# A change to a kernel

A Trainium2 kernel in raw Bass. Each change is traced through the code before it is run; then its result is given, and at the end why.

## The inputs

From the reference program:

~~~python
D_MODEL = 1024
BATCH = 1
SEQ = 256
DEPTH = 2
GRID_W = 64
CTX_LEN = 256
N_EVEN = (DEPTH + 1) // 2
N_ODD = DEPTH // 2
N_MOD = 6
FNET_GROUPS = 4
FNET_GROUP_DIM = 128
FNET_WIDTH = FNET_GROUPS * FNET_GROUP_DIM
NA_HEADS = 8
NA_HEAD_DIM = 64
NA_WIDTH = NA_HEADS * NA_HEAD_DIM
NA_KH_MAX = 8
NA_KW = 16
EVEN_IN_WIDTH = FNET_WIDTH + 3 * NA_WIDTH
EVEN_MIX_WIDTH = FNET_WIDTH + NA_WIDTH
GQA_Q_HEADS = 12
GQA_KV_HEADS = 3
GQA_HEAD_DIM = 64
GQA_Q_WIDTH = GQA_Q_HEADS * GQA_HEAD_DIM
GQA_KV_WIDTH = GQA_KV_HEADS * GQA_HEAD_DIM
Q_BLOCK = 128
ROPE_THETA = 10000.0
S5_GROUPS = 16
S5_GROUP_DIM = 16
S5_WIDTH = S5_GROUPS * S5_GROUP_DIM
S5_STATE = 64
S5_DT_MIN = 0.001
S5_DT_MAX = 0.1
ODD_IN_WIDTH = GQA_Q_WIDTH + 2 * GQA_KV_WIDTH + S5_WIDTH
ODD_MIX_WIDTH = GQA_Q_WIDTH + S5_WIDTH
D_FF_DENSE = 2816
N_EXPERTS = 8
TOP_K = 2
D_FF_EXPERT = 3584
EPS = 1e-6
NEG_INF = -1e30
kernel_name = 'hybrid_fourier_natten_gqa_s5_moe_dit'
~~~

The reference program's inputs, by name, type and shape:

~~~text
x: float32 [1, 256, 1024]
c: float32 [1, 1024]
ctx: float32 [1, 256, 1024]
c_ctx: float32 [1024]
ev_mod_w: float32 [1, 1024, 6144]
ev_mod_b: float32 [1, 6144]
ev_norm_mix: float32 [1, 1024]
ev_norm_ffn: float32 [1, 1024]
ev_w_in: float32 [1, 1024, 2048]
ev_q_gain: float32 [1, 64]
ev_k_gain: float32 [1, 64]
ev_rpb: float32 [1, 8, 15, 31]
ev_w_out: float32 [1, 1024, 1024]
ev_ffn_w1: float32 [1, 1024, 2816]
ev_ffn_w3: float32 [1, 1024, 2816]
ev_ffn_w2: float32 [1, 2816, 1024]
od_mod_w: float32 [1, 1024, 6144]
od_mod_b: float32 [1, 6144]
od_norm_mix: float32 [1, 1024]
od_norm_ffn: float32 [1, 1024]
od_w_in: float32 [1, 1024, 1408]
od_q_gain: float32 [1, 64]
od_k_gain: float32 [1, 64]
od_s5_a_re: float32 [1, 2, 16, 64]
od_s5_a_im: float32 [1, 2, 16, 64]
od_s5_log_step: float32 [1, 2, 16]
od_s5_b_re: float32 [1, 2, 16, 64, 16]
od_s5_b_im: float32 [1, 2, 16, 64, 16]
od_s5_c_re: float32 [1, 2, 16, 16, 64]
od_s5_c_im: float32 [1, 2, 16, 16, 64]
od_s5_d: float32 [1, 256]
od_s5_glu_w: float32 [1, 256, 256]
od_s5_glu_b: float32 [1, 256]
od_w_out: float32 [1, 1024, 1024]
od_router_w: float32 [1, 1024, 8]
od_router_b: float32 [1, 8]
od_exp_w1: float32 [1, 8, 1024, 3584]
od_exp_w3: float32 [1, 8, 1024, 3584]
od_exp_w2: float32 [1, 8, 3584, 1024]
~~~

## The kernel

This version passes the check below. Parts that the changes do not touch are left out, as marked.

~~~python
from contextlib import ExitStack
import numpy as np
import concourse.bass as bass
from concourse import mybir
F32 = mybir.dt.float32
F32R = mybir.dt.float32r
I32 = mybir.dt.int32
ALU = mybir.AluOpType
ACT = mybir.ActivationFunctionType
AX = mybir.AxisListType.X
P = 128
D = 1024
DC = D // P
SEQ = CTX = 256
GRID_W = 64
LAT_TILES, TILES = SEQ // P, (SEQ + CTX) // P
TOK = SEQ + CTX
HD = 64
NA_HEADS, NA_KW, NA_DR = 8, 16, 15
ROWS = SEQ // GRID_W
QH, KVH = 12, 3
S5_GROUPS, S5_DIM, S5_STATE = 16, 16, 64
PAIRS = S5_GROUPS // 2
UNITS = 2 * PAIRS
FF = 2816
FC = FF // P
NE, FE = 8, 3584
EC = FE // P
EPS = 1e-6
# ... lines 30 to 35 stand in the diff
S_OUT_O = S_IN_O + 4
S_MOE = S_OUT_O + 2
W13_SLOTS, W2_SLOTS = EC // 2, EC // 4
GATHER_AT = 8
E_UNITS = 2 * (W13_SLOTS + W2_SLOTS)
AHEAD = 3
F_UNITS = 2 * (UP_SLOTS + DOWN_SLOTS)
PASSES = ((0, 0), (0, 1), (1, 0))
RES_FFN = 8 * len(FG)
C_ID, C_REV, C_TRI, C_ONE, C_IOTA, C_MASK, C_COS, C_SIN = 0, 128, 256, 384, 512, 640, 704, 832
C_ALL = 960
V_COND, V_NORM, V_MODB, V_ARE, V_AIM, V_STEP, V_D, V_GLUB = 0, 16, 48, 144, 160, 176, 192, 194
V_HEAD, V_RB, V_RW, V_ALL = 196, 452, 460, 524
H_EQ, H_EK, H_OQ, H_OK = range(4)
M_SH1, M_SC1, M_G1, M_SH2, M_SC2, M_G2 = range(0, 48, 8)
S_R, S_PW = 21, 22
ROUND = 12582912.0
LN2_PARTS = (0.693359375, float(np.log(2) - 0.693359375))
TURN_PARTS = (6.28125, 0.0019340515136718750, float(2 * np.pi - 6.28125 - 0.0019340515136718750))
def constants():
    c = np.zeros((P, C_ALL), np.float32)
    i = np.arange(P)
# ... lines 58 to 62 left out
    q, k = (i % GRID_W)[:, None], np.arange(GRID_W)[None, :]
    start = np.clip(q - NA_KW // 2, 0, GRID_W - NA_KW)
    c[:, C_MASK:C_MASK + GRID_W] = np.where((k >= start) & (k < start + NA_KW), 0.0, -1e30)
    freq = 10000.0 ** (-np.arange(HD // 4, dtype=np.float32) / np.float32(HD // 4))
    for t in range(LAT_TILES):
        tok = t * P + i
        ang = np.concatenate([(tok // GRID_W)[:, None].astype(np.float32) * freq,
                              (tok % GRID_W)[:, None].astype(np.float32) * freq], 1).astype(np.float32)
        cos, sin = np.cos(ang), np.sin(ang)
        c[:, C_COS + t * HD:C_COS + (t + 1) * HD] = np.repeat(cos, 2, 1)
        c[:, C_SIN + t * HD:C_SIN + (t + 1) * HD] = np.stack([-sin, sin], 2).reshape(P, HD)
    return c
def dft_constants():
    n = np.arange(SEQ)
    ang = 2 * np.pi * ((n[:, None] * n[None, :]) % SEQ) / SEQ
    tok = np.concatenate([np.cos(ang), np.sin(ang)], 1).reshape(2, P, 2 * SEQ).transpose(1, 0, 2)
    n = np.arange(P)
    ang = 2 * np.pi * ((n[:, None] * n[None, :]) % P) / P
    ch = np.concatenate([np.cos(ang), -np.sin(ang)], 1) / np.sqrt(SEQ * P)
    return np.concatenate([tok.reshape(P, 4 * SEQ), ch], 1).astype(np.float32)
def build(nc, a, out):
    ctx = ExitStack()
    with ctx:
        def sb(name, shape, dt=F32):
            return ctx.enter_context(nc.sbuf_tensor(name, shape, dt))
        def sem(name):
            return ctx.enter_context(nc.semaphore(name))
        bank = [ctx.enter_context(nc.psum_tensor(f"bank{i}", [P, 512], F32)) for i in range(8)]
        with nc.sbuf_tensor("ring", [P, HALVES, HALF], F32) as ring:
            pass
        with nc.sbuf_tensor("rest", [P, HALVES, HALF], F32R) as rest:
            pass
        sb("held_ring", [P, HALVES, HALF])
        with nc.sbuf_tensor("rows", [P, 6 * D], F32) as rows:
            pass
        WR = sb("WR", [P, HALVES, HALF], F32R)
        X = sb("X", [P, TILES, D])
        with ExitStack() as mixing:
            def mix(name, shape, dt=F32):
                return mixing.enter_context(nc.sbuf_tensor(name, shape, dt))
            S = mix("S", [P, 6656])
            HT = mix("HT", [P, 4096])
            B = mix("B", [P, FC * TOK])
        with ExitStack() as dense:
            def ffn(name, shape, dt=F32):
                return dense.enter_context(nc.sbuf_tensor(name, shape, dt))
            GF = ffn("GF", [P, 2, D])
# ... lines 110 to 112 left out
            with nc.sbuf_tensor("gTr", [P, 2, max(FG), TOK], F32R) as gTr:
                pass
            xnf = ffn("xnf", [P, TILES, D])
        with ExitStack() as moe:
            def exp(name, shape, dt=F32):
                return moe.enter_context(nc.sbuf_tensor(name, shape, dt))
# ... lines 119 to 137 left out
        hT = HT[:, :].rearrange("p (c t) -> p c t", c=DC)
        xn = B[:, 0:TILES * D].rearrange("p (t d) -> p t d", t=TILES)
        hn = B[:, 0:4 * TOK * 4].rearrange("p (n t c) -> p n t c", n=4, t=TILES)
        oT = B[:, 2048:2048 + DC * TOK].rearrange("p (c t) -> p c t", c=DC)
        G = S[:, 0:2 * D].rearrange("p (s d) -> p s d", s=2)
# ... lines 143 to 171 left out
        lo = [S[:, 1024 + 256 * i:1280 + 256 * i].rearrange("p (u n) -> p u n", u=UNITS) for i in range(2)]
# ... lines 173 to 181 left out
        pick = B[:, 2048:4352].rearrange("p (t e s) -> p t e s", t=2, e=NE + 1)
        gTall = B[:, 4352:6400].rearrange("p (e t) -> p e t", e=NE)
        gpick = B[:, 6400:8448].rearrange("p (t e s) -> p t e s", t=2, e=NE)
# ... lines 185 to 188 left out
        half_landed = [sem(f"half{i}_landed") for i in range(HALVES)]
# ... lines 190 to 216 left out
        y5_ready, y5_gelu, glu_landed, glu_psum, glu_sig, ssm_ready = (
            sem("y5_ready"), sem("y5_gelu"), sem("glu_landed"), sem("glu_psum"), sem("glu_sig"), sem("ssm_ready"))
        logits, top_gap, top_exp, sel_ready, ranks, flag_ready = (
            sem("logits"), sem("top_gap"), sem("top_exp"), sem("sel_ready"), sem("ranks"), sem("flag_ready"))
        pick_ready, gpick_turned, gta_act, gta_dve = (
            sem("pick_ready"), sem("gpick_turned"), sem("gta_act"), sem("gta_dve"))
        e_gather, xf_act, xf_dve, xe_hi, xe_lo, e_silu, e_gated, e_turned, heT_hi, heT_lo = (
            sem("e_gather"), sem("xf_act"), sem("xf_dve"), sem("xe_hi"), sem("xe_lo"), sem("e_silu"),
            sem("e_gated"), sem("e_turned"), sem("heT_hi"), sem("heT_lo"))
        y_act, y_dve, e_scatter, e_added, gte_ready = (
            sem("y_act"), sem("y_dve"), sem("e_scatter"), sem("e_added"), sem("gte_ready"))
        final_ready, halves_reused = sem("final_ready"), sem("halves_reused")
        out_done = sem("out_done")
        block = ctx.enter_context(nc.Block())
        def part(i, h, n=HALF):
            return (WR if i == 0 else rest)[:, h % HALVES, 0:n]
        def slot(i):
# ... lines 234 to 240 stand in the diff
                F_SLOTS.append(("up", n))
                F_ORDER += [("up", n, m) for m in range(2)]
            for d in range(2):
                F_SLOTS.append(("down", q, d))
                F_ORDER += [("down", q, d, kh) for kh in range(2)]
        def read(i):
            if i < S_IN_E:
                return mod_psum, i + 1
            if i < S_MOD[1]:
                return in_psum, 4 * (i - S_IN_E + 1)
            if i < S_OUT_E:
                return mod_psum, 12 + i - S_MOD[1] + 1
            if i < S_FFN:
                return res_psum, 4 * (i - S_OUT_E + 1)
            if i < S_IN_O:
                return unit_done, 2 * (i - S_FFN + 1)
# ... lines 257 to 263 stand in the diff
            what = F_ORDER[g]
            return HALF if what[0] == "up" else FG[what[1]] // 2 * 512
        MOD_FILL = []
        for n in range(12):
            cuts = (0, 4, 8) if n < 4 else (0, 3, 6, 8)
            MOD_FILL += [(n, range(x, y)) for x, y in zip(cuts, cuts[1:])]
        NORMS = [(0, M_SH1, M_SC1, 4, 0), (0, M_SH2, M_SC2, 4, 8),
                 (1, M_SH1, M_SC1, 4, 8 + RES_FFN), (1, M_SH2, M_SC2, 2, 12 + RES_FFN)]
        def XN(q):
            return xnf if q == 1 else xn
        GATES = [(0, M_G1, 2), (0, M_G2, 2), (1, M_G1, 1), (1, M_G2, 1)]
        qT, kT = hT[:, 0:4], hT[:, 4:8]
        def even_jobs():
            jobs = []
            for h in range(NA_HEADS):
                rows = slice(64 * (h % 2), 64 * (h % 2) + HD)
                for t in range(2):
                    jobs.append((qT[rows, h // 2, t * P:(t + 1) * P], kT[rows, h // 2, :], TOK,
                                 [hn[:, 3, k, h * HD:(h + 1) * HD] for k in range(4)], h % 2, h, 0))
            for h in range(NA_HEADS):
                rows = slice(64 * (h % 2), 64 * (h % 2) + HD)
                for t in range(2, 4):
                    jobs.append((qT[rows, h // 2, t * P:(t + 1) * P], kT[rows, h // 2, SEQ:], CTX,
                                 [hn[:, 3, 2 + k, h * HD:(h + 1) * HD] for k in range(2)], h % 2, h, 1))
            return jobs
        EVEN_JOBS = even_jobs()
        ODD_JOBS = [(qTo[64 * (h % 2):64 * (h % 2) + HD, h // 2, t * P:(t + 1) * P],
                     kTo[64 * (h % 2):64 * (h % 2) + HD, h // 4, :], TOK,
                     [vn[:, k, (h // 4) * HD:(h // 4 + 1) * HD] for k in range(4)], h % 2, h, 0)
                    for h in range(QH) for t in range(2)]
# ... lines 294 to 351 stand in the diff
                        sp.wait_ge(*read(S_MOE - RING + u // 2))
                    expert_half(0, NE * rnd, u, rnd > 0)
                with sp.Fori(0, NE - 1) as e:
                    for u in range(HALVES, E_UNITS):
                        expert_half(e, e + NE * rnd, u, True)
                    for u in range(HALVES):
                        expert_half(e + 1, e + 1 + NE * rnd, u, True)
                for u in range(HALVES, E_UNITS):
                    expert_half(NE - 1, NE - 1 + NE * rnd, u, True)
            expert_weights(0)
            sp.wait_ge(flag_ready, 1)
            crowded = sp.value_load(flag[0:1, 0:1], min_val=0, max_val=1)
            with sp.If(crowded > 0):
                expert_weights(1)
            for t in range(LAT_TILES):
                sp.wait_ge(final_ready, 2 * (t + 1))
                sp.dma_start(out[0, t * P:(t + 1) * P, :], X[:, t, :]).then_inc(out_done, 16)
            sp.wait_ge(out_done, 16 * LAT_TILES)
        @block.tensor
        def _(pe):
            def modulation():
                pe.wait_ge(cond_ready, 1)
                pe.wait_ge(cst_landed, 16)
                for n in range(13):
                    if n < 12:
# ... lines 377 to 379 left out
                        w = slot(n).rearrange("p (k n) -> p k n", k=DC)
# ... lines 381 to 392 left out
            def modulation_part(n, chunks):
                if chunks[0] == 0:
                    if n == 0:
                        pe.wait_ge(four_o, 8)
                    wait_slot(pe, S_MOD[1] + n)
                    pe.wait_ge(mod_row, 12 + n)
                w = slot(S_MOD[1] + n).rearrange("p (k n) -> p k n", k=DC)
# ... lines 400 to 408 left out
            def norm_turn(q):
                tiles = NORMS[q][3]
                pe.wait_ge(xn_ready, sum(NORMS[i][3] for i in range(q + 1)))
# ... lines 412 to 423 left out
            def w_in_even():
                wait_ht(0)
                for j in range(16):
                    n, t = divmod(j, 4)
                    if t == 0:
                        wait_slot(pe, S_IN_E + n)
# ... lines 430 to 434 left out
                    w = slot(S_IN_E + n).rearrange("p (k n) -> p k n", k=DC)
                    for c in range(DC):
                        mm = pe.matmul(bank[4 + j % 4][:, :], hT[:, c, t * P:(t + 1) * P], w[:, c, :],
                                       start=(c == 0), stop=(c == DC - 1))
                    mm.then_inc(in_psum, 1)
            def qk_turn_even():
                for j in range(8):
                    n, c = divmod(j, 4)
# ... lines 443 to 450 left out
            def fourier():
# ... lines 452 to 454 left out
                for u in range(9):
                    if u < 8:
                        s, g = divmod(u, 4)
# ... lines 458 to 504 left out
            def gate_rows(q):
                layer, m, streams = GATES[q]
                k = 2 * sum(GATES[i][2] for i in range(q))
# ... lines 508 to 520 left out
            def w_out(slot0, tiles, oTv, r0):
                for half in range(2):
                    wait_slot(pe, slot0 + half)
                    w = slot(slot0 + half).rearrange("p (k n) -> p k n", k=DC)
                    for t in range(tiles):
                        r = r0 + half * tiles + t
# ... lines 527 to 532 left out
            def dense_swiglu(r0):
                for u, what in enumerate(F_ORDER):
                    pe.wait_ge(split_lo, u + 1)
                    if what[0] == "up":
                        n, m = what[1:]
                        w = [part(i, 2 * S_FFN + u).rearrange("p (k n) -> p k n", k=DC) for i in range(2)]
# ... lines 539 to 542 left out
                        if u and F_ORDER[u - 1][0] == "down":
                            q = F_ORDER[u - 1][1]
                            pe.wait_ge(res_gated, r0 + 8 * (q + 1))
                        for f in range(2):
                            for c in range(DC):
                                if u == 0 and f == 0:
                                    pe.wait_ge(ht_lo, c + 1)
                                for x, (i, j) in enumerate(PASSES):
# ... lines 551 to 553 left out
                    else:
                        q, d, kh = what[1:]
                        k0, ks = sum(FG[:q]), FG[q] // 2
                        w = [part(i, 2 * S_FFN + u, ks * 512).rearrange("p (k n) -> p k n", k=ks) for i in range(2)]
                        if kh == 0:
                            if d == 0 and q:
                                pe.wait_ge(res_gated, r0 + 8 * q - 4)
                            if d == 1:
                                pe.wait_ge(g_full, k0 + FG[q])
                        for k in range(ks):
                            c = ks * kh + k
                            if d == 0:
                                pe.wait_ge(g_lo, k0 + c + 1)
                            for t in range(TILES):
                                for x, (i, j) in enumerate(PASSES):
                                    mm = pe.matmul(bank[t + (4 if d == 0 else 0)][:, :],
                                                   gTr[:, i, c, t * P:(t + 1) * P], w[j][:, k, :],
                                                   start=(c == 0 and x == 0), stop=(c == FG[q] - 1 and x == 2))
# ... lines 572 to 576 left out
            fourier()
            pe.wait_ge(qk_act, 4)
            pe.wait_ge(qk_dve, 4)
            attention(EVEN_JOBS, 0)
            modulation_turn()
            gate_rows(0)
            pe.wait_ge(o_ready, len(EVEN_JOBS) // 2)
            pe.wait_ge(four_o, 8)
            w_out(S_OUT_E, 4, oT, 0)
            norm_turn(1)
            gate_rows(1)
            dense_swiglu(8)
            def w_in_odd():
                wait_ht(2)
                for i, (n, t) in enumerate(IN_JOBS):
                    if t == 0:
                        wait_slot(pe, S_IN_O + n)
# ... lines 594 to 602 stand in the diff
                for jj in range(10):
                    j = 8 + jj
                    if jj == 0:
                        pe.wait_ge(head_ready, 12)
                    if jj == 3:
                        pe.wait_ge(head_ready, 16)
                    if jj == 6:
                        pe.wait_ge(in_copied, 16)
                    pe.wait_ge(qk_act if j % 2 == 0 else qk_dve, j // 2)
                    for t in range(4):
                        o = bank[j % 2][:, t * P:(t + 1) * P]
                        if jj < 3:
                            mm = pe.transpose(o, qn[:, t % 2, (2 * jj + t // 2) * P:(2 * jj + t // 2 + 1) * P], ident)
                        elif jj < 6:
                            mm = pe.transpose(o, kn[:, t, jj - 3, :, :].rearrange("p b d -> p (b d)"), ident)
                        elif jj < 8:
                            mm = pe.transpose(o, un[:, (t + 2) % 4, (jj - 6) * P:(jj - 5) * P], ident)
# ... lines 620 to 623 left out
            def s5():
# ... lines 625 to 636 left out
                for k in range(UNITS + 1):
                    if k < UNITS:
                        j, d = divmod(k, 2)
# ... lines 640 to 646 left out
                    if k >= 1:
                        j, d = divmod(k - 1, 2)
                        r, u = 32 * (j % 4), PAIRS * d + j
                        pe.wait_ge(s5_s, k)
                        for i, c in enumerate((C5[0], C5neg, C5[1], C5[1])):
# ... lines 652 to 670 left out
            w_out(S_OUT_O, 2, oTo, 8 + RES_FFN)
# ... lines 672 to 674 left out
            for t in range(2):
                for c in range(DC):
                    mm = pe.matmul(bank[2][:, 8 * t:8 * t + 8], hT[:, c, t * P:(t + 1) * P],
# ... lines 678 to 682 left out
            for o, parts in ((0, [(tri, 0)]), (8, [(one, 0), (tri, 1)]), (16, [(one, 0), (one, 1)])):
                for k, (m, t) in enumerate(parts):
                    mm = pe.matmul(bank[3][:, o:o + 8], m, sel[:, 8 * t:8 * t + 8], start=(k == 0),
                                   stop=(k == len(parts) - 1))
            mm.then_inc(ranks, 1)
            def gather(e, n):
                pe.wait_ge(e_added, 4 * n + 1)
                for h in range(2):
                    for j in range(4):
                        c = 4 * h + j
                        for t in range(2):
                            mm = pe.matmul(bank[6 + h][:, j * P:(j + 1) * P], xn[:, t, c * P:(c + 1) * P],
                                           pick[:, t, bass.ds(e, 1), :].rearrange("p o s -> p (o s)"),
                                           start=(t == 0), stop=(t == 1))
                    mm.then_inc(e_gather, 1)
            def turn_hidden(n, m):
                pe.wait_ge(e_gated, 2 + W13_SLOTS * n + m + 1)
                pe.wait_ge(heT_lo, W13_SLOTS * n + m + 1)
# ... lines 701 to 703 left out
            def expert(e, rnd):
                n = e + NE * rnd
                g = F_UNITS + E_UNITS * n
                pe.wait_ge(xe_lo, n + 1 + rnd)
                for u in range(E_UNITS):
                    pe.wait_ge(split_lo, g + u + 1)
                    w = [part(i, 2 * S_MOE + u) for i in range(2)]
                    if u < 2 * W13_SLOTS:
                        m, kh = divmod(u, 2)
                        if kh == 0:
                            pe.wait_ge(e_gated, W13_SLOTS * n + m + 1)
                        for k in range(4):
                            for x, (i, j) in enumerate(PASSES):
# ... lines 717 to 723 left out
                    else:
                        v = u - 2 * W13_SLOTS
                        pe.wait_ge(heT_lo, 2 + W13_SLOTS * n + v + 1)
                        for k in range(2):
                            c = 2 * v + k
                            for h in range(2):
                                for x, (i, j) in enumerate(PASSES):
                                    mm = pe.matmul(bank[4 + h][:, :], heTr[:, i, c, :],
                                                   w[j][:, D * k + 512 * h:D * k + 512 * h + 512],
                                                   start=(c == 0 and x == 0), stop=(c == EC - 1 and x == 2))
                        mm.then_inc(unit_done, 1)
                        if v == 0:
                            turn_hidden(n, W13_SLOTS - 1)
# ... lines 737 to 741 left out
                for k in range(4):
                    h, t = divmod(k, 2)
# ... lines 744 to 749 left out
            def experts(rnd):
# ... lines 751 to 753 left out
                gather(0, NE * rnd)
# ... lines 755 to 763 left out
                with pe.Fori(0, NE) as e:
                    expert(e, rnd)
            experts(0)
            pe.wait_ge(flag_ready, 1)
            crowded = pe.value_load(flag[0:1, 0:1], min_val=0, max_val=1)
            with pe.If(crowded > 0):
                experts(1)
        @block.scalar
        def _(act):
# ... lines 773 to 775 left out
            act.dma_start(X[:, 2:4, :], a["ctx"][0].rearrange("(t p) d -> p t d", p=P)).then_inc(x_landed, 16)
# ... lines 777 to 795 left out
            def modulate(q):
                layer, sh, sc = NORMS[q][0:3]
                act.wait_ge(coef_ready, q + 1)
                for c in range(0, DC, 2):
# ... lines 800 to 802 left out
                    dst = hf[:, c % 4, :] if q == 1 else hT[:, c, :]
                    for s in range(NORMS[q][3] // 2):
                        ins = act.activation(dst[:, s * SEQ:(s + 1) * SEQ], bank[c % 4][:, s * SEQ:(s + 1) * SEQ],
# ... lines 806 to 813 left out
            for j in range(16):
                n, t = divmod(j, 4)
# ... lines 816 to 823 left out
            for j in range(0, 8, 2):
                act.wait_ge(qk_turned, j + 1)
                act.activation(hT[:, j, :], bank[0][:, :], ACT.Copy).then_inc(qk_act, 1)
# ... lines 827 to 849 left out
                        act.activation(pT[:, (k // 2) % 2, 0:keys // P, (k % 2) * P:(k % 2 + 1) * P],
                                       bank[3 + k % 2][:, 0:keys].rearrange("p (k q) -> p k q", q=P),
                                       ACT.Copy).then_inc(pt_ready, 1)
            def gate_rows(q):
                layer, m, streams = GATES[q]
                k = 2 * sum(GATES[i][2] for i in range(q))
                if q:
                    act.wait_ge(res_gated, [0, 8, 8 + RES_FFN, 12 + RES_FFN][q])
                if q % 2 == 0:
                    act.wait_ge(prob_turned, len(EVEN_JOBS) + (len(ODD_JOBS) if q else 0))
                for s in range(streams):
                    for half in range(2):
                        act.wait_ge(gate_psum, k + 1)
                        g = (G[:, s, :], GF[:, s, :], G[:, s, :], G2)[q]
                        act.activation(g[:, half * 512:(half + 1) * 512], bank[7][:, :],
                                       ACT.Copy).then_inc(gate_ready, 1)
                        k += 1
# ... lines 867 to 873 stand in the diff
                act.activation(part(0, h, n), ring[:, h % HALVES, 0:n], ACT.Copy).then_inc(split_hi, 1)
            act.wait_ge(mod_turned, 2)
            for g in range(2):
                split(g, 2 * S_FFN + g)
            squares(1)
            modulate(1)
            gate_rows(1)
            for g in range(2, AHEAD):
                split(g, 2 * S_FFN + g)
            for u, what in enumerate(F_ORDER):
                if u + AHEAD < F_UNITS:
                    split(u + AHEAD, 2 * S_FFN + u + AHEAD)
                if what[0] == "down":
                    continue
                n, m = what[1:]
                if m == 0:
# ... lines 890 to 894 left out
                else:
                    for f in range(2):
                        act.wait_ge(g_full, 2 * n + f + 1)
                        act.activation(gTr[:, 0, (2 * n + f) % max(FG), :], gf[:, f, :], ACT.Copy).then_inc(g_hi, 1)
# ... lines 899 to 904 left out
            for i, (n, t) in enumerate(IN_JOBS):
# ... lines 906 to 910 left out
                w_ = (512, 256, 192)[n]
# ... lines 912 to 915 left out
                act.activation(sqo[:, i % 2, 0:w_], ps[:, 0:w_], ACT.Square).then_inc(in_squared, 1)
                if n == 2:
                    act.activation(vn[:, t, :], ps[:, 192:384], ACT.Copy).then_inc(in_copied, 1)
                root(hss[:, 0:w_ // HD])
            for j in range(8, 18, 2):
                act.wait_ge(qk_turned, j + 1)
                jj = j - 8
                dst = (HT[:, 512 * jj:512 * jj + 512] if jj < 6 else uT[(jj - 6) // 2][:, jj % 2, :])
                act.activation(dst, bank[0][:, :], ACT.Copy).then_inc(qk_act, 1)
            act.dma_start(gluw, a["od_s5_glu_w"][0].rearrange("(k p) n -> p k n", p=P)).then_inc(glu_landed, 16)
            act.wait_ge(s5_turned, 1)
            act.activation(BT[0], bank[2][:, :], ACT.Copy).then_inc(s5_bt_act, 1)
            act.wait_ge(y5_ready, 1)
            act.activation(y5s[:, :, :], y5[:, :, :], ACT.Gelu_apprx_tanh).then_inc(y5_gelu, 1)
            act.wait_ge(glu_psum, 1)
            for m in range(2):
                ins = act.activation(y5[:, m, :], bank[6][:, m * SEQ:(m + 1) * SEQ], ACT.Sigmoid,
                                     bias=vec[:, V_GLUB + m:V_GLUB + m + 1])
# ... lines 934 to 940 stand in the diff
            gate_rows(2)
            split_unit(0, 0)
            split_unit(0, 1)
            squares(3)
            modulate(3)
            gate_rows(3)
            for u in range(2, AHEAD + 1):
                split_unit(0, u)
            act.wait_ge(top_gap, 1)
            act.activation(s5v[:, R_T, 4:6], s5v[:, R_T, 2:4], ACT.Exp).then_inc(top_exp, 1)
            def tasks(n, u, rnd):
                g = F_UNITS + E_UNITS * n
                if u < 2 * W13_SLOTS and u % 2 == 1:
                    m = u // 2
                    act.wait_ge(unit_done, g + u + 1)
                    act.activation(sile[:, m % 2, :], bank[m % 2][:, 0:256], ACT.Silu).then_inc(e_silu, 1)
                    if m >= 1:
                        turned(n, m - 1)
                if u == 2 * W13_SLOTS:
                    turned(n, W13_SLOTS - 1)
                if u == 2 * W13_SLOTS + GATHER_AT:
                    gathered(n + rnd + 1)
                if u == E_UNITS - 1:
                    act.wait_ge(unit_done, g + E_UNITS)
# ... lines 965 to 974 left out
            def turned(n, m):
                act.wait_ge(e_turned, W13_SLOTS * n + m + 1)
                act.activation(heTr[:, 0, 2 * m:2 * m + 2, :], bank[2 + m % 2][:, 0:2 * P]
                               .rearrange("p (c s) -> p c s", c=2), ACT.Copy).then_inc(heT_hi, 1)
            def expert(n, rnd, last):
                for u in range(1, E_UNITS):
                    if u + AHEAD < E_UNITS:
                        split_unit(n, u + AHEAD)
                    elif not last:
                        split_unit(n + 1, u + AHEAD - E_UNITS)
# ... lines 985 to 987 left out
            def experts(rnd):
# ... lines 989 to 992 left out
                gathered((NE + 1) * rnd)
                for u in range(AHEAD + 1) if rnd else ():
                    split_unit(NE * rnd, u)
                with act.Fori(0, NE - 1) as e:
                    expert(e + NE * rnd, rnd, False)
                expert(NE - 1 + NE * rnd, rnd, True)
            experts(0)
            act.wait_ge(flag_ready, 1)
            crowded = act.value_load(flag[0:1, 0:1], min_val=0, max_val=1)
            with act.If(crowded > 0):
                experts(1)
        @block.vector
        def _(dve):
# ... lines 1006 to 1033 left out
            def normed(q):
                tiles = NORMS[q][3]
                dve.wait_ge(square_sum, sum(NORMS[i][3] for i in range(q + 1)))
                rsqrt_mean(rstd[:, 0:tiles], ss[:, 0:tiles], D)
# ... lines 1038 to 1040 left out
            def modulate(q):
                layer, sh = NORMS[q][0:2]
                for c in range(1, DC, 2):
# ... lines 1044 to 1046 left out
                    dst = hf[:, c % 4, :] if q == 1 else hT[:, c, :]
                    for s in range(NORMS[q][3] // 2):
                        ins = dve.tensor_scalar(dst[:, s * SEQ:(s + 1) * SEQ], bank[c % 4][:, s * SEQ:(s + 1) * SEQ],
# ... lines 1050 to 1056 left out
            def gated_sum(half_tiles, r0, banks, buf, gate, wait):
                dve.wait_ge(gate_ready, wait)
                for k, (half, t) in enumerate(half_tiles):
                    r = r0 + k
# ... lines 1061 to 1081 left out
            for j in range(4, 12):
                n, t = divmod(j, 4)
# ... lines 1084 to 1092 left out
            for j in range(1, 8, 2):
                dve.wait_ge(qk_turned, j + 1)
                dve.tensor_copy(hT[:, j, :], bank[1][:, :]).then_inc(qk_dve, 1)
            for u in range(8):
                s, g = divmod(u, 4)
# ... lines 1098 to 1137 left out
            def split(g):
                h, n = 2 * S_FFN + g, unit_width(g)
                dve.wait_ge(split_hi, g + 1)
                dve.tensor_tensor(part(1, h, n), ring[:, h % HALVES, 0:n], part(0, h, n).bitcast(F32),
# ... lines 1142 to 1151 left out
            for u, what in enumerate(F_ORDER):
                if u + AHEAD < F_UNITS:
                    split(u + AHEAD)
                if what[0] == "up" and what[2] == 1:
                    n = what[1]
# ... lines 1157 to 1162 left out
                    for f in range(2):
                        c = (2 * n + f) % max(FG)
# ... lines 1165 to 1167 left out
                if what[0] == "down" and what[3] == 1:
                    q, d = what[1:3]
# ... lines 1170 to 1176 left out
            for i, (n, t) in enumerate(IN_JOBS[:8]):
                heads = (8, 4, 3)[n]
                w_ = heads * HD
                dve.wait_ge(in_squared, 8 + i + 1)
                dve.tensor_reduce(hss[:, 0:heads], sqo[:, i % 2, 0:w_].rearrange("p (h d) -> p h d", d=HD), AX,
# ... lines 1182 to 1184 left out
                dst = (kn[:, t, :, 0, :] if n == 2 else
                       qn[:, t, 512 * n:512 * n + w_].rearrange("p (h d) -> p h d", d=HD))
                dve.tensor_tensor(dst, bank[4 + i % 4][:, 0:w_].rearrange("p (h d) -> p h d", d=HD),
# ... lines 1188 to 1190 left out
            for j in range(9, 18, 2):
                dve.wait_ge(qk_turned, j + 1)
                jj = j - 8
                dst = (HT[:, 512 * jj:512 * jj + 512] if jj < 6 else uT[(jj - 6) // 2][:, jj % 2, :])
                dve.tensor_copy(dst, bank[1][:, :]).then_inc(qk_dve, 1)
# ... lines 1196 to 1198 left out
            for k in range(UNITS):
                j, d = divmod(k, 2)
# ... lines 1201 to 1234 left out
            def split_unit(n, u):
                h = 2 * S_MOE + u
                dve.wait_ge(split_hi, F_UNITS + E_UNITS * n + u + 1)
                dve.tensor_tensor(part(1, h), ring[:, h % HALVES, :], part(0, h).bitcast(F32),
# ... lines 1239 to 1249 left out
            def wide(x):
                return x.unsqueeze(2).to_broadcast([P, 2, NE])
            top = s5v[:, R_T, :]
            dve.memset(acc[:, :, :], 0.0)
            dve.memset(pick[:, :, NE, :], 0.0)
# ... lines 1255 to 1257 left out
            step(dve.tensor_tensor(R(R_L), bank[2][:, 0:16].rearrange("p (t e) -> p t e", t=2),
                                   vec[:, V_RB:V_RB + 8].unsqueeze(1).to_broadcast([P, 2, NE]), ALU.add))
            step(dve.tensor_scalar(R(R_C), cst[:, C_IOTA:C_IOTA + 8].unsqueeze(1).to_broadcast([P, 2, NE]),
                                   -1.0, float(NE), ALU.mult, ALU.add))
            for k, (src, hot) in enumerate(((R_L, R_O1), (R_L2, R_O2))):
                step(dve.tensor_reduce(top[:, 8 + 2 * k:10 + 2 * k], R(src), AX, ALU.max))
                step(dve.tensor_tensor(R(R_EQ), R(src), wide(top[:, 8 + 2 * k:10 + 2 * k]), ALU.is_equal))
# ... lines 1265 to 1285 left out
            def tasks(n, u, rnd):
                g = F_UNITS + E_UNITS * n
                if u < 2 * W13_SLOTS and u % 2 == 1:
                    m = u // 2
                    dve.wait_ge(e_silu, W13_SLOTS * n + m + 1)
# ... lines 1291 to 1294 left out
                if u == 2 * W13_SLOTS:
                    turned(n, W13_SLOTS - 1)
                if u == 2 * W13_SLOTS + GATHER_AT:
                    gathered(n + rnd + 1)
                if u == E_UNITS - 1:
                    dve.wait_ge(unit_done, g + E_UNITS)
                    dve.tensor_copy(ye[:, 512:1024], bank[5][:, :]).then_inc(y_dve, 1)
            def turned(n, m):
                dve.wait_ge(heT_hi, W13_SLOTS * n + m + 1)
# ... lines 1304 to 1315 left out
            def scattered(n):
                for k in range(4):
                    h, t = divmod(k, 2)
# ... lines 1319 to 1321 left out
            def expert(n, rnd, last):
                for u in range(1, E_UNITS):
                    if u + AHEAD < E_UNITS:
                        split_unit(n, u + AHEAD)
                    elif not last:
                        split_unit(n + 1, u + AHEAD - E_UNITS)
# ... lines 1328 to 1331 left out
            def experts(rnd):
                iota, rank = cst[:, C_IOTA:C_IOTA + P], (R_POS, R_POS2)[rnd]
                for table, times in ((pick, R_SEL), (gpick, R_GATE)):
                    for e in range(NE):
# ... lines 1336 to 1344 left out
                gathered((NE + 1) * rnd)
                for u in range(AHEAD + 1) if rnd else ():
                    split_unit(NE * rnd, u)
                with dve.Fori(0, NE - 1) as e:
                    expert(e + NE * rnd, rnd, False)
                expert(NE - 1 + NE * rnd, rnd, True)
# ... lines 1351 to 1353 left out
            experts(0)
            crowded = dve.value_load(flag[0:1, 0:1], min_val=0, max_val=1)
            with dve.If(crowded > 0):
                experts(1)
# ... lines 1358 to 1364 left out
        def _(pool):
# ... lines 1366 to 1370 left out
            def residual(half_tiles, r0, buf):
                for k, (half, t) in enumerate(half_tiles):
                    r = r0 + k
# ... lines 1374 to 1388 left out
            step(pool.tensor_scalar(V(4), V(3), float(1 / np.log(2)), ROUND, ALU.mult, ALU.add))
            step(pool.tensor_scalar(V(4), V(4), -ROUND, None, ALU.add))
            for part in LN2_PARTS:
                step(pool.tensor_scalar(V(5), V(4), -part, None, ALU.mult))
# ... lines 1393 to 1406 left out
            step(pool.tensor_scalar(K_, V(6), 1.0 / (2 * np.pi), ROUND, ALU.mult, ALU.add))
            step(pool.tensor_scalar(K_, K_, -ROUND, None, ALU.add))
            for part in TURN_PARTS:
                step(pool.tensor_scalar(V(20), K_, -part, None, ALU.mult))
# ... lines 1411 to 1418 left out
            for _ in range(8):
# ... lines 1420 to 1434 left out
            for j in range(8):
                n, t = divmod(j, 4)
# ... lines 1437 to 1441 left out
            def load_bias(h):
                for t in range(2):
                    for q in range(2):
                        row = 2 * t + q
                        src = bass.AP(a["rpb"].tensor, (h * NA_DR + 7 - row) * RPB_PAD,
                                      [[1, GRID_W], [RPB_PAD, ROWS], [1, GRID_W]])
                        pool.dma_start(bias_raw[64 * q:64 * q + 64, h % 2, t * SEQ:(t + 1) * SEQ]
                                       .rearrange("p (r c) -> p r c", r=ROWS), src).then_inc(bias_landed[h % 2], 16)
# ... lines 1450 to 1464 left out
            for q in range(len(FG)):
# ... lines 1466 to 1468 left out
            for i, (x, y, op) in enumerate(((0, 1, ALU.subtract), (1, 0, ALU.add))):
# ... lines 1470 to 1479 left out
            for tab in (lo, hi):
                for i in range(2):
                    step(pool.memset(tab[i][:, :, 0:1], 1.0 - i))
            for k in range(9):
                row = S_PW
                tab, m = (lo, 1 << k) if k < 4 else (hi, 1 << (k - 4))
# ... lines 1486 to 1489 left out
            for i, (n, t) in enumerate(IN_JOBS[:8]):
# ... lines 1491 to 1511 left out
            for k in range(UNITS):
                j, d = divmod(k, 2)
                u = PAIRS * d + j
                h = [x[:, u, :].unsqueeze(2).to_broadcast([P, 32, 16]) for x in hi]
                l = [x[:, u, :].unsqueeze(1).to_broadcast([P, 32, 16]) for x in lo]
# ... lines 1517 to 1528 left out
            def experts(rnd):
                pool.wait_ge(gta_act, 2 * (rnd + 1))
                pool.wait_ge(gta_dve, 2 * (rnd + 1))
                with pool.Fori(0, NE) as e:
                    n = e + NE * rnd
                    pool.wait_ge(e_gather, 2 * (n + rnd) + 4)
                    pool.tensor_copy(gTe[:, :], gTall[:, bass.ds(e, 1), :]
                                     .rearrange("p o t -> p (o t)")).then_inc(gte_ready, 1)
            experts(0)
            pool.wait_ge(flag_ready, 1)
            crowded = pool.value_load(flag[0:1, 0:1], min_val=0, max_val=1)
            with pool.If(crowded > 0):
                experts(1)
_OUTS = [((1, SEQ, D), "float32")]
def host_layout(inp):
    f = {k: np.ascontiguousarray(np.asarray(v)) for k, v in inp.items()}
    v = np.zeros((P, V_ALL), np.float32)
    def cols(x):
        return x.reshape(-1, P).T
    v[:, V_COND:V_COND + 16] = np.stack([cols(f["c"][0]), cols(f["c_ctx"])], 2).reshape(P, 16)
    for q, n in enumerate(("ev_norm_mix", "ev_norm_ffn", "od_norm_mix", "od_norm_ffn")):
        v[:, V_NORM + 8 * q:V_NORM + 8 * q + 8] = cols(f[n][0])
    for q, n in enumerate(("ev_mod_b", "od_mod_b")):
        v[:, V_MODB + 48 * q:V_MODB + 48 * q + 48] = cols(f[n][0])
    def states(x):
        return x.reshape(2, PAIRS, 2 * S5_STATE).transpose(2, 0, 1).reshape(P, UNITS)
    v[:, V_ARE:V_ARE + 16] = states(f["od_s5_a_re"][0])
    v[:, V_AIM:V_AIM + 16] = states(f["od_s5_a_im"][0])
    v[:, V_STEP:V_STEP + 16] = states(np.repeat(f["od_s5_log_step"][0][:, :, None], S5_STATE, 2))
    v[:, V_D:V_D + 2] = cols(f["od_s5_d"][0])
    v[:, V_GLUB:V_GLUB + 2] = cols(f["od_s5_glu_b"][0])
    for q, n in enumerate(("ev_q_gain", "ev_k_gain", "od_q_gain", "od_k_gain")):
        v[:, V_HEAD + HD * q:V_HEAD + HD * (q + 1)] = f[n][0][None, :]
    v[:, V_RW:V_RW + 64] = f["od_router_w"][0].reshape(DC, P, NE).transpose(1, 0, 2).reshape(P, 64)
    v[:, V_RB:V_RB + 8] = f["od_router_b"][0][None, :]
    rpb = np.zeros((NA_HEADS, NA_DR, RPB_PAD), np.float32)
    rpb[:, :, 63 - (NA_KW - 1):63 + NA_KW] = f["ev_rpb"][0][:, :, ::-1]
    bb = np.zeros((2, 2, S5_STATE, UNITS, 2, S5_DIM), np.float32)
    cc = np.zeros((2, 2, S5_STATE, UNITS, 2, S5_DIM), np.float32)
    for part, s in enumerate(("re", "im")):
        for g in range(2):
            bb[part, g, :, :, g, :] = (f[f"od_s5_b_{s}"][0].reshape(2, PAIRS, 2, S5_STATE, S5_DIM)[:, :, g]
                                       .transpose(2, 0, 1, 3).reshape(S5_STATE, UNITS, S5_DIM))
            cc[part, g, :, :, g, :] = (f[f"od_s5_c_{s}"][0].reshape(2, PAIRS, 2, S5_DIM, S5_STATE)[:, :, g]
# ... lines 1573 to 1580 stand in the diff
    import concourse.bacc as bacc
    from concourse.bass_utils import run_bass_kernel_spmd
    nc = bacc.Bacc("TRN2", target_bir_lowering=False, num_devices=1)
    arrays = host_layout(inputs)
    a = {n: nc.dram_tensor(f"in_{n}", x.shape, mybir.dt.from_np(x.dtype), kind="ExternalInput").ap()
         for n, x in arrays.items()}
    out = nc.dram_tensor("out_0", _OUTS[0][0], F32, kind="ExternalOutput").ap()
    build(nc, a, out)
    r = run_bass_kernel_spmd(nc, [{f"in_{n}": x for n, x in arrays.items()}], core_ids=[0])
    return r.results[0]["out_0"]
~~~

## The check

Each version is built for the chip and then run in the instruction-level simulator with its race detector on. The run must end, and the outputs must be finite and agree with the reference within bounds. A version can fail by a data race, a semaphore race, a deadlock, NaN or inf, wrong values, a read of memory that it has not written, or a refusal by the build. The simulator fills memory that was never written with NaN and refuses most reads of bytes that still belong to an earlier tile.

## Change 1, to the kernel above

~~~diff
--- before.py
+++ after.py
@@ -30,6 +30,7 @@
 RPB_PAD = 127
 RING, HALVES, HALF = 3, 6, 2048
 FG = [6, 6, 6, 4]
+IN_COLS = [(0, 512), (512, 256), (768, 384), (1152, 256)]
 UP_SLOTS, DOWN_SLOTS = FC // 2, 2 * len(FG)
 S_MOD, S_IN_E, S_OUT_E, S_FFN = [0, 16], 12, 28, 30
 S_IN_O = S_FFN + UP_SLOTS + DOWN_SLOTS
@@ -234,7 +235,7 @@
             return ring[:, 2 * (i % RING):2 * (i % RING) + 2, :].rearrange("p h n -> p (h n)")
         def wait_slot(eng, i):
             for h in (2 * i, 2 * i + 1):
-                eng.wait_ge(half_landed[h % HALVES], 32 * (h // HALVES + 1))
+                eng.wait_ge(half_landed[h % HALVES], 16 * (h // HALVES + 1))
         F_ORDER, F_SLOTS = [], []
         for q, ks in enumerate(FG):
             for n in range(sum(FG[:q]) // 2, sum(FG[:q + 1]) // 2):
@@ -257,7 +258,6 @@
             if i < S_OUT_O:
                 return in_psum, 16 + [2, 4, 8, 12][i - S_IN_O]
             return res_psum, 8 + 2 * (i - S_OUT_O + 1)
-        IN_COLS = [(0, 512), (512, 256), (768, 384), (1152, 256)]
         IN_JOBS = [(n, t) for n in range(4) for t in range(LAT_TILES if n < 2 else TILES)]
         ATTN_E = 4 * NA_HEADS
         def unit_width(g):
@@ -294,58 +294,36 @@
         (R_L, R_EQ, R_L2, R_C, R_O1, R_O2, R_SEL, R_GATE, R_POS, R_POS2, R_T) = range(11)
         @block.sync
         def _(sp):
-            def load(i, parts):
+            def load(i, w, n=HALF):
                 if i >= RING:
                     sp.wait_ge(*read(i - RING))
-                for k, (dst, src) in enumerate(parts):
-                    sp.dma_start(dst, src).then_inc(half_landed[(2 * i + k // 2) % HALVES], 16)
-            def columns(i, w, lo, n):
-                dst = slot(i)[:, 0:DC * n].rearrange("p (k n) -> p k n", k=DC)
-                src = w.rearrange("(k p) n -> p k n", p=P)[:, :, lo:lo + n]
-                load(i, [(dst[:, k:k + 2], src[:, k:k + 2]) for k in range(0, DC, 2)])
-            def up_slot(i, n):
-                dst = slot(i).rearrange("p (m k n) -> p m k n", m=2, k=DC)
-                src = [a[w][0].rearrange("(k p) n -> p k n", p=P) for w in ("ev_ffn_w1", "ev_ffn_w3")]
-                load(i, [(dst[:, m, k:k + 4], src[m][:, k:k + 4, 256 * n:256 * n + 256])
-                         for m in range(2) for k in (0, 4)])
-            def down_slot(i, q, d):
-                k0, ks = sum(FG[:q]), FG[q] // 2
-                dst = ring[:, 2 * (i % RING):2 * (i % RING) + 2, 0:ks * 512].rearrange("p h (k n) -> p h k n", k=ks)
-                src = a["ev_ffn_w2"][0].rearrange("(k p) n -> p k n", p=P)[:, :, 512 * d:512 * d + 512]
-                load(i, [(dst[:, h, k:e], src[:, k0 + ks * h + k:k0 + ks * h + e])
-                         for h in range(2) for k, e in ((0, 1), (1, ks))])
+                for h in range(2):
+                    sp.dma_start(ring[:, (2 * i + h) % HALVES, 0:n],
+                                 w[h, :, 0:n]).then_inc(half_landed[(2 * i + h) % HALVES], 16)
             for n in range(12):
-                columns(S_MOD[0] + n, a["ev_mod_w"][0], 512 * n, 512)
+                load(S_MOD[0] + n, a["ev_mod"][n])
             for n in range(4):
-                columns(S_IN_E + n, a["ev_w_in"][0], 512 * n, 512)
+                load(S_IN_E + n, a["ev_in"][n])
             for n in range(12):
-                columns(S_MOD[1] + n, a["od_mod_w"][0], 512 * n, 512)
+                load(S_MOD[1] + n, a["od_mod"][n])
             for n in range(2):
-                columns(S_OUT_E + n, a["ev_w_out"][0], 512 * n, 512)
+                load(S_OUT_E + n, a["ev_out"][n])
             for j, what in enumerate(F_SLOTS):
-                (up_slot if what[0] == "up" else down_slot)(S_FFN + j, *what[1:])
-            for n, (lo_, w_) in enumerate(IN_COLS):
-                columns(S_IN_O + n, a["od_w_in"][0], lo_, w_)
+                if what[0] == "up":
+                    load(S_FFN + j, a["ffn_up"][what[1]])
+                else:
+                    load(S_FFN + j, a["ffn_down"][2 * what[1] + what[2]], FG[what[1]] // 2 * 512)
+            for n, (_, w_) in enumerate(IN_COLS):
+                load(S_IN_O + n, a["od_in"][n], w_ * DC // 2)
             for n in range(2):
-                columns(S_OUT_O + n, a["od_w_out"][0], 512 * n, 512)
+                load(S_OUT_O + n, a["od_out"][n])
             def expert_half(e, n, u, wait):
                 h = (2 * S_MOE + u) % HALVES
                 if wait:
                     sp.wait_ge(unit_done, F_UNITS + E_UNITS * n + u - HALVES + 1)
                     sp.sem_inc(halves_reused, 1)
-                if u < 2 * W13_SLOTS:
-                    m, k = divmod(u, 2)
-                    dst = ring[:, h, :].rearrange("p (k m n) -> p k m n", k=4, m=2)
-                    for i, w in enumerate((a["od_exp_w1"], a["od_exp_w3"])):
-                        sp.dma_start(dst[:, :, i, :],
-                                     w[0, bass.ds(e, 1), 512 * k:512 * k + 512, 256 * m:256 * m + 256]
-                                     .rearrange("o (k p) n -> p (o k) n", p=P)).then_inc(half_landed[h], 16)
-                else:
-                    r0 = 2 * P * (u - 2 * W13_SLOTS)
-                    for i in range(2):
-                        sp.dma_start(ring[:, h, i * D:(i + 1) * D],
-                                     a["od_exp_w2"][0, bass.ds(e, 1), r0 + i * P:r0 + (i + 1) * P, :]
-                                     .rearrange("o p n -> p (o n)")).then_inc(half_landed[h], 16)
+                sp.dma_start(ring[:, h, :], a["experts"][bass.ds(e, 1), u]
+                             .rearrange("o p n -> p (o n)")).then_inc(half_landed[h], 16)
             def expert_weights(rnd):
                 for u in range(HALVES):
                     if rnd == 0:
@@ -594,9 +572,10 @@
                     if i >= 4:
                         pe.wait_ge(*((in_normed, i + 5) if i - 4 < 8 else (in_copied, i + 1)))
                     w_ = IN_COLS[n][1]
-                    w = slot(S_IN_O + n)[:, 0:DC * w_].rearrange("p (k n) -> p k n", k=DC)
+                    h = 2 * ((S_IN_O + n) % RING)
+                    w = ring[:, h:h + 2, 0:DC // 2 * w_].rearrange("p h (k n) -> p h k n", n=w_)
                     for c in range(DC):
-                        mm = pe.matmul(bank[4 + i % 4][:, 0:w_], hT[:, c, t * P:(t + 1) * P], w[:, c, :],
+                        mm = pe.matmul(bank[4 + i % 4][:, 0:w_], hT[:, c, t * P:(t + 1) * P], w[:, c // 4, c % 4, :],
                                        start=(c == 0), stop=(c == DC - 1))
                     mm.then_inc(in_psum, 1)
             def turn_odd():
@@ -867,7 +846,7 @@
             attention(EVEN_JOBS, 0)
             gate_rows(0)
             def split(g, h):
-                act.wait_ge(half_landed[h % HALVES], 32 * (h // HALVES + 1))
+                act.wait_ge(half_landed[h % HALVES], 16 * (h // HALVES + 1))
                 if g >= HALVES:
                     act.wait_ge(unit_done, g - HALVES + 1)
                 n = unit_width(g)
@@ -934,7 +913,7 @@
             ins.then_inc(glu_sig, 1)
             def split_unit(n, u):
                 h = 2 * S_MOE + u
-                act.wait_ge(half_landed[h % HALVES], 32 * (h // HALVES + 1) + n * (32 * E_UNITS // HALVES))
+                act.wait_ge(half_landed[h % HALVES], 16 * (h // HALVES + 1) + n * (16 * E_UNITS // HALVES))
                 act.wait_ge(unit_done, F_UNITS + E_UNITS * n + u - HALVES + 1)
                 act.activation(part(0, h), ring[:, h % HALVES, :], ACT.Copy).then_inc(split_hi, 1)
             attention(ODD_JOBS, ATTN_E)
@@ -1573,8 +1552,29 @@
                                        .transpose(3, 0, 1, 2).reshape(S5_STATE, UNITS, S5_DIM))
     arrays = {"vec": v, "cst": constants(), "dft": dft_constants(), "rpb": rpb,
               "s5b": bb.reshape(2, P, UNITS * 32), "s5c": cc.reshape(2, P, UNITS * 32)}
-    for n in ("x", "ctx", "ev_mod_w", "ev_w_in", "ev_w_out", "ev_ffn_w1", "ev_ffn_w3", "ev_ffn_w2", "od_mod_w",
-              "od_w_in", "od_s5_glu_w", "od_w_out", "od_router_w", "od_exp_w1", "od_exp_w3", "od_exp_w2"):
+    def slots(w, cols):
+        x = np.zeros((len(cols), 2, P, HALF), np.float32)
+        for i, (at, n) in enumerate(cols):
+            x[i, :, :, :n * DC // 2] = (w[:, at:at + n].reshape(2, DC // 2, P, n).transpose(0, 2, 1, 3)
+                                        .reshape(2, P, n * DC // 2))
+        return x
+    def strips(w):
+        return slots(w, [(at, 512) for at in range(0, w.shape[1], 512)])
+    arrays.update(ev_mod=strips(f["ev_mod_w"][0]), ev_in=strips(f["ev_w_in"][0]), od_mod=strips(f["od_mod_w"][0]),
+                  ev_out=strips(f["ev_w_out"][0]), od_out=strips(f["od_w_out"][0]),
+                  od_in=slots(f["od_w_in"][0], IN_COLS))
+    up = np.stack([f["ev_ffn_w1"][0], f["ev_ffn_w3"][0]])
+    arrays["ffn_up"] = (up.reshape(2, DC, P, UP_SLOTS, 256).transpose(3, 0, 2, 1, 4).reshape(UP_SLOTS, 2, P, HALF))
+    down = np.zeros((DOWN_SLOTS, 2, P, HALF), np.float32)
+    for q, ks in enumerate(FG):
+        part = f["ev_ffn_w2"][0][P * sum(FG[:q]):P * sum(FG[:q + 1])].reshape(2, ks // 2, P, 2, 512)
+        down[2 * q:2 * q + 2, :, :, :ks // 2 * 512] = part.transpose(3, 0, 2, 1, 4).reshape(2, 2, P, ks // 2 * 512)
+    arrays["ffn_down"] = down
+    w13 = np.stack([f["od_exp_w1"][0], f["od_exp_w3"][0]], 1).reshape(NE, 2, 2, 4, P, W13_SLOTS, 256)
+    w13 = w13.transpose(0, 5, 2, 4, 3, 1, 6).reshape(NE, 2 * W13_SLOTS, P, HALF)
+    w2 = f["od_exp_w2"][0].reshape(NE, 2 * W2_SLOTS, 2, P, D).transpose(0, 1, 3, 2, 4).reshape(NE, 2 * W2_SLOTS, P, HALF)
+    arrays["experts"] = np.concatenate([w13, w2], 1)
+    for n in ("x", "ctx", "od_s5_glu_w"):
         arrays[n] = f[n]
     return arrays
 def kernel(**inputs):
~~~

### Trace

1. Hunks in order.
 - Module level gains `IN_COLS`; the copy inside `build` goes away.
 - `wait_slot` waits for `16 * (h // HALVES + 1)` where it had 32.
 - On sync, `load` makes one DMA per half with an increment of 16. `columns`, `up_slot` and `down_slot` go. `expert_half` issues one DMA from `a["experts"]`.
 - In `w_in_odd`, the odd input weights are read as `[p, h, k, n]` over two ring halves.
 - `split` and `split_unit` on scalar use 16 per fill.
 - `host_layout` builds `ev_mod`, `ev_in`, `od_mod`, `ev_out`, `od_out`, `od_in`, `ffn_up`, `ffn_down`, `experts`; the raw weight arrays go.

2. `IN_COLS`: does every reader still find it? `IN_JOBS` does not use it; the sync loop, `w_in_odd` and `host_layout` do, and the name is now global to all three. Starts 0, 512, 768, 1152 and widths 512, 256, 384, 256 end at 1408. `ODD_IN_WIDTH` is 768 + 384 + 256 = 1408, so the columns match.

3. Fill counting on `half_landed`. Slot i covers halves 2i and 2i+1 modulo 6, and each gets exactly one `then_inc(..., 16)`. Slot 0: half 0 reaches 16, and the wait is 16*(0//6+1)=16. Slot 3: h=6, half 0 reaches 32, wait 16*2=32. Slot 30 (`S_FFN`): h=60, 60%6=0, the eleventh fill, 176; `split` waits 16*11=176. Slot 54, the last before the experts: h=108 and 109, halves 0 and 1, fill 19, 304, and the formula gives 16*19. The counts agree at the first, middle and last slots.

4. Experts. `UP_SLOTS`=11, `DOWN_SLOTS`=8, so `S_IN_O`=49, `S_OUT_O`=53, `S_MOE`=55. For u=0, h=110, half 2. Earlier fills of half 2 are h=2,8,...,104, which is 18; the next makes 19, 304. `split_unit` waits 16*(110//6+1)=304 at n=0. `E_UNITS`=2*(14+7)=42, so each expert fills a half 7 times and n adds 16*42//6=112 = 7*16. At u=41, h=151, half 1: fills h=1..109 are 19, expert fills u=5,11,...,41 are 7, total 26, and 151//6+1=26. For n=7 the extra is 784 on both sides. Exact.

5. Can a wait of 16 pass before all of a half's data has landed? Previously two DMAs shared a count; now one DMA owns each half's 16. The Trainium skill's DMA page says the full increment of 16 means all data landed, while intermediate values, and a count shared by two DMAs in flight, do not. A refill of the same half comes only after `sp.wait_ge(*read(i - RING))` or the `unit_done` wait in `expert_half`, and those counts come from work that had itself waited for the earlier fill. So two DMAs on one half's semaphore are not in flight together.

6. Do the removed blocks take waits with them? `columns`, `up_slot` and `down_slot` all ended in `load`, whose only wait `if i >= RING` stays. `expert_half` keeps `unit_done` and `sem_inc(halves_reused, 1)`. The first six halves keep `read(S_MOE - RING + u // 2)`: u=0 asks for slot 52, `in_psum` 16+12=28, and slot 52 owns halves 2 and 3, the same as h=110 and 111. u=2 gives slot 53, halves 4 and 5; u=4 gives slot 54, halves 0 and 1. Each reuse waits for the right slot.

7. Layout of the strips. Host: `w[:, at:at+n].reshape(2, 4, P, n).transpose(0, 2, 1, 3)` gives [half, p, k, n] with matrix row (4*half+k)*128+p. The PE readers use `slot(n).rearrange("p (k n) -> p k n", k=DC)` at n=512; 4*512=2048=`HALF`, so chunk 5 lies in half 1 at k=1, as stored. Strip counts: 6144/512=12 for each modulation, 2048/512=4 for `ev_in`, 1024/512=2 for both outputs. All match the sync loops.

8. Odd input, where half strides matter since strips are narrower. For n=2, w_=384: `load` writes `ring[:, h, 0:1536]` in each half, because `w_ * DC // 2` = 3072//2. PE reads `ring[:, h:h + 2, 0:1536]` as k=4, n=384 and picks `w[:, c // 4, c % 4, :]`. c=0: half 0, columns 0..383. c=5: half 1, 384..767. c=7: half 1, 1152..1535. Written and read extents agree; nothing beyond is read. Widths 256 give 1024 per half likewise. h = 2*((49+n)%3) is 2, 4, 0, 2, always a pair inside 6. The moving operand keeps partitions in dim 0 and a unit-step run of w_ columns.

9. `ffn_up`: the reshape (2, 8, 128, 11, 256), transpose (3,0,2,1,4), gives [slot, w1/w3, p, k, 256]. The PE reads unit m as `p (k n)`, k=8, 8*256=2048; half m holds matrix m, as the old `dst` did. `what[1]` is n, running 0..10.

10. `ffn_down`: rows (h, k, p), columns (d, 512), to [d, h, p, k, n], stored at 2q+d. `F_SLOTS` entries are `("down", q, d)`, so `a["ffn_down"][2 * what[1] + what[2]]` picks it. Width: q=0, 6//2*512=1536; q=3, 1024, equal to `unit_width`. PE chunk c = ks*kh+k matches h=kh. Row total: 22 chunks = 2816. No short read.

11. `experts`: w13 becomes (expert, slot 14, khalf 2, p, k 4, m 2, 256), flattened to units 2*slot+khalf. The old code had `m, k = divmod(u, 2)` and `dst` as `p (k m n)`, the same order. w2: unit v, p, two chunks, D, giving columns i*D for chunk 2v+i, as the PE's `D * k + 512 * h` expects. 14+... units: 28+14=42 = `E_UNITS`, so `u` stays in range, and e+1 reaches 7 at most.

12. Is the new DMA operand legal? `a["experts"][bass.ds(e, 1), u]` leaves [1, 128, 2048]; `"o p n -> p (o n)"` was already used on the old w2 source with the same kind of dynamic slice. The result is 128 rows of 8 KiB, contiguous, onto 128 partitions: 128 runs over 16 engines, far below the 65,535 descriptors the Trainium skill names in its DMA page. The dynamic offset reaches 7*42*128*2048*4 bytes, about 308 MB, inside 32 bits.

13. Missing names: printed lines read `od_s5_glu_w`, `x`, `ctx`, `rpb`, and these remain. `od_router_w` is copied into `vec` at `V_RW`; any other use of a dropped array would be in lines not printed, as would any other 32-count wait. No printed line shows one.

14. Weighing. Counts, halves, layouts, extents and reuse waits all agree. The riskiest new access is the two-half read in `w_in_odd`, closed by the extent `0:DC // 2 * w_` equal to the load width `w_ * DC // 2` and the host's `:n * DC // 2`. The forecast is a pass; the remaining risk lies in unseen lines and in the builder's handling of the mixed dynamic index.

Verdict before the run: it passes the check (chance of passing: 92 in 100).

### Result

The version passed the check. It also gave the right result on a Trainium2 chip.

## Why change 1 passed

A near version read memory that it had not written, or went out of bounds:

~~~text
RuntimeError: Attempt to read data for sbuf tensor ring (id: 6) accessed memory that's potentially conflicting with
  - rest (line 94, 
~~~

From that version to this one:

~~~diff
--- before.py
+++ after.py
@@ -573,7 +573,8 @@
                         pe.wait_ge(*((in_normed, i + 5) if i - 4 < 8 else (in_copied, i + 1)))
                     w_ = IN_COLS[n][1]
-                    w = slot(S_IN_O + n)[:, 0:DC * w_].rearrange("p (k n) -> p k n", k=DC)
+                    h = 2 * ((S_IN_O + n) % RING)
+                    w = ring[:, h:h + 2, 0:DC // 2 * w_].rearrange("p h (k n) -> p h k n", n=w_)
                     for c in range(DC):
-                        mm = pe.matmul(bank[4 + i % 4][:, 0:w_], hT[:, c, t * P:(t + 1) * P], w[:, c, :],
+                        mm = pe.matmul(bank[4 + i % 4][:, 0:w_], hT[:, c, t * P:(t + 1) * P], w[:, c // 4, c % 4, :],
                                        start=(c == 0), stop=(c == DC - 1))
                     mm.then_inc(in_psum, 1)
~~~

The easiest place to break was the odd input projection, where the host layout, load and matmul must agree on strips narrower than 512. `load(S_IN_O + n, a["od_in"][n], w_ * DC // 2)` fills only the first 4·w_ floats of each half: 1024 for width 256, 1536 for width 384. `h = 2 * ((S_IN_O + n) % RING)`, `ring[:, h:h + 2, 0:DC // 2 * w_]` and `w[:, c // 4, c % 4, :]` read exactly that extent in both halves, matching the host's two groups of four chunks.

The near version flattened the slot and took `0:DC * w_`. Width 512 still fits: 4096 floats, both halves full. For n=1 it takes floats 0..2047 of half 4, but the load wrote only 0..1023; chunk 4 starts at 1024. Those bytes were last written through `rest`, which is allocated at the address `ring` gave up (`with ... : pass`, then `held_ring`), when the vector engine split the feed-forward weights with `part(1, h, n)`. The message fits: a read for `ring` meets memory conflicting with `rest`. It names neither instruction nor column, so n=1, chunk 4 is the likely first read. The deciding rule, extent read equals extent loaded, comes from the code; the ownership test comes from the checker.

The trace in hindsight. The forecast was right. Step 8 decided it: it ran widths 256 and 384 and matched load and matmul extents per half (step 14 added the host's `:n * DC // 2`), although it did not name the `rest` alias behind the danger. Step 13 is false in "printed lines read `od_s5_glu_w`, `x`, `ctx`, `rpb`": the kernel's read of `x` is not printed; the other three are. Step 13 also rested on left-out lines for other uses of dropped arrays and other waits. The run settles that, and step 14's doubt about the builder and the mixed dynamic index: the version built, passed and gave the right result on the chip.

To carry over. When a loader starts packing narrow weight strips per half of a ring slot, check that every reader of that slot indexes by half with the same extent, since a flat view that agrees at full width reads bytes the load did not write at smaller widths.
